# A change to a kernel

A Trainium2 kernel in raw Bass. Each change is traced through the code before it is run; then its result is given, and at the end why.

## The inputs

From the reference program:

~~~python
D_MODEL = 1024
BATCH = 1
SEQ = 256
DEPTH = 2
CTX_LEN = 256
GRID_W = 64
N_HEADS = 16
HEAD_DIM = D_MODEL // N_HEADS
D_FF = 2816
N_MIXERS = 2
NA_KH_MAX = 8
NA_KW = 16
NA_QC = 16
NA_KBW = 2 * NA_KW
CONV_W = 3
ROPE_BASE = 10000.0
N_MOD = 9
N_NA_LAYERS = (DEPTH + N_MIXERS - 1) // N_MIXERS
N_CONV_LAYERS = DEPTH // N_MIXERS
DN_ALPHA = (2.0 * DEPTH) ** 0.25
DN_BETA = (8.0 * DEPTH) ** -0.25
LN_EPS = 1e-6
N_META = 16
CHUNK = 128
PAD = CHUNK
ROPE_THETA = 10000.0
EPS = 1e-6
LB_FLOOR = 1e-30
RET_HEADS = 4
RET_DK = 128
RET_DV = 256
HG_HEADS = 8
HG_DK = 128
HG_DV = 128
DA_HEADS = 8
DA_DH = 64
DA_DV = 2 * DA_DH
N_BRANCH = 3
BRANCH_WIDTH = 1024
Q_BLOCK = 128
MASK_VALUE = -1e30
RET_QK_W = RET_HEADS * RET_DK
RET_V_W = RET_HEADS * RET_DV
HG_K_W = HG_HEADS * HG_DK
HG_V_W = HG_HEADS * HG_DV
DA_QK_W = DA_HEADS * 2 * DA_DH
DA_V_W = DA_HEADS * DA_DV
IN_WIDTH = sum(IN_SPLITS)
F32 = jnp.float32
_drawn_inputs = setup_inputs
def setup_inputs(seed=0):
    out = dict(first_inputs(seed))
    for name, value in second_inputs(seed + 1).items():
        if name != "x":
            out[name + "_2"] = value
    return out
def setup_inputs(seed=0):
    import zlib
    import numpy as np
    out = dict(_drawn_inputs(seed))
    spreads = {}
    factors = {'na_rpb': 26.951,
     'hg_lb_2': 13.119,
     'da_subln_g_2': 4.827,
     'norm_ffn_g_2': 2.842,
     'ffn_conv_b_2': 5.51,
     'norm_final_g_2': 8.114}
    for name, (base, spread) in spreads.items():
        noise = np.random.default_rng([zlib.crc32(name.encode()), seed]).standard_normal(out[name].shape)
        drawn = base * np.exp(spread * noise) if base else spread * noise
        out[name] = jnp.asarray(drawn.astype(out[name].dtype))
    for name, factor in factors.items():
        out[name] = (out[name] * factor).astype(out[name].dtype)
    return out
~~~

## The kernel

This version passes the check below. Parts that the changes do not touch are left out, as marked.

~~~python
from contextlib import ExitStack
import math
import numpy as np
import concourse.bass as bass
from concourse import mybir
F32 = mybir.dt.float32
F32R = mybir.dt.float32r
I32 = mybir.dt.int32
ALU = mybir.AluOpType
ACT = mybir.ActivationFunctionType
AX = mybir.AxisListType
P = 128
# ... lines 13 to 18 left out
N_META = 16
# ... lines 20 to 33 left out
GRID_W, GRID_H = 64, SEQ // 64
RH = 4
HH = 8
DH = 8
ALPHA = (2.0 * DEPTH) ** 0.25
EPS = 1e-6
IN_W = 13312
TURN = 4
CHUNKS = ((0, 128), (128, 128), (256, 16))
LEVELS = (1, 2, 4, 8, 16, 32, 64)
NEG = -1e30
COLS = {}
_at = 0
for _name, _n in (("c", 2 * KT), ("ada_b", DEPTH * 9 * KT), ("ln_g", DEPTH * 3 * KT), ("ln_b", DEPTH * 3 * KT),
                  ("mix_g", DEPTH * KT), ("ffn_g", DEPTH * KT), ("final_g", KT), ("sc_w", 3 * KT),
                  ("conv_w", DEPTH * 3 * 2 * FT), ("conv_b", DEPTH * 2 * FT), ("hg_lb", DEPTH * KT),
                  ("subln", DEPTH), ("lam", DEPTH * 4)):
    COLS[_name] = _at
    _at += _n
NCOL = _at
C1 = {"ident": 0, "rot": 128, "cos": 256, "sin": 512, "colmask": 768, "fold": 832}
NC1 = 840
C2 = {"rot_r": 0, "rot_d": 128, "cos_r": 256, "sin_r": 528, "cos_d": 800, "sin_d": 1072,
      "gap": 1344, "dmask": 2160, "reset": 2976, "levels": 3248}
NC2 = 3248 + 8 * 128
def rotation(half, width):
    r = np.zeros((P, P), np.float32)
    for base in range(0, P, width):
        for d in range(half):
            r[base + half + d, base + d] = -1.0
            r[base + d, base + half + d] = 1.0
    return r
def first_constants():
    out = np.zeros((P, NC1), np.float32)
    out[:, 0:128] = np.eye(P)
    out[:, C1["rot"]:C1["rot"] + P] = rotation(HD // 4, HD // 2)
    t = np.arange(SEQ)
    inv = 10000.0 ** (-np.arange(HD // 4) / (HD // 4))
    for p in range(P):
        d = p % HD
        pos = (t // GRID_W) if d < HD // 2 else (t % GRID_W)
        ang = pos * inv[d % (HD // 4)]
        out[p, C1["cos"]:C1["cos"] + SEQ] = np.cos(ang)
        out[p, C1["sin"]:C1["sin"] + SEQ] = np.sin(ang)
    for p in range(P):
        start = min(max(p % GRID_W - 8, 0), GRID_W - 16)
        row = np.full(GRID_W, NEG, np.float32)
        row[start:start + 16] = 0.0
        out[p, C1["colmask"]:C1["fold"]] = row
        if p % 32 < 2 * TURN:
            out[p, C1["fold"] + p % 32] = 1.0
    return out
def second_constants():
    out = np.zeros((P, NC2), np.float32)
    out[:, 0:P] = rotation(64, 128)
    out[:, P:2 * P] = rotation(32, 64)
    pos = np.arange(T2, dtype=np.float32)
    for key, dim in (("_r", 128), ("_d", 64)):
        inv = (np.float32(10000.0) ** (-np.arange(0, dim, 2, dtype=np.float32) / np.float32(dim))).astype(np.float32)
        ang = inv[np.arange(P) % (dim // 2)][:, None] * pos[None, :]
        out[:, C2["cos" + key]:C2["cos" + key] + T2] = np.cos(ang)
        out[:, C2["sin" + key]:C2["sin" + key] + T2] = np.sin(ang)
    for n, (t0, w) in enumerate(CHUNKS):
        k = t0 + np.arange(w)
        gap = pos[None, :] - k[:, None]
        out[:w, C2["gap"] + n * T2:C2["gap"] + (n + 1) * T2] = np.where(gap >= 0, gap, 1e6)
        if n == 2:
            gap = pos[None, :] - (T2 - 32 + np.arange(P) % 32)[:, None]
            w = P
        out[:w, C2["dmask"] + n * T2:C2["dmask"] + (n + 1) * T2] = np.where(-gap >= 0, 0.0, NEG)
    reset = np.ones(T2, np.float32)
    reset[[t0 for t0, _ in CHUNKS]] = 0.0
    out[:, C2["reset"]:C2["reset"] + T2] = reset
    i = np.arange(P)
    masks = [i[:, None] == i[None, :]]
    for s in LEVELS:
        same = (i[:, None] // (2 * s)) == (i[None, :] // (2 * s))
        masks.append(same & (i[:, None] % (2 * s) < s) & (i[None, :] % (2 * s) >= s))
    for n, m in enumerate(masks):
        out[:, C2["levels"] + n * P:C2["levels"] + (n + 1) * P] = m
# ... lines 114 to 119 stand in the diff
        steps.append(dict(name=name, units=units, src=src, layer=layer, t0=t0, T=T, kch=kch, unroll=unroll))
    def plain(ap, col0=0):
        v = ap.rearrange("(k p) n -> p k n", p=P)
        def src(u, k0, nk):
            n0 = (nk + 1) // 2
            return [(v[:, k0 + a:k0 + b, bass.ds(col0 + UW * u, UW)], slice(a, b), slice(0, UW))
                    for a, b in ((0, n0), (n0, nk))]
        return src
    def paired(ap, first, second):
        v = ap.rearrange("(k p) n -> p k n", p=P)
        def src(u, k0, nk):
            return [(v[:, k0:k0 + nk, bass.ds(at + P * u, P)], slice(0, nk), slice(x * P, (x + 1) * P))
                    for x, at in enumerate((first, second))]
        return src
    for layer in range(DEPTH):
        for r in range(3):
            T = T1 if (layer, r) == (0, 0) else SEQ
            if r != 1:
                half = 0 if r == 0 else 1
                add("glu", FT, paired(w["ffn_w_in"][layer, half], 0, F), layer, T=T, unroll=(layer, r) == (0, 0))
                add("res", 4, plain(w["ffn_w_out"][layer, half]), layer, T=T, kch=DEEP)
                steps[-1]["r"] = r
            elif layer == 0:
                add("v", 4, plain(w["na_w_qkv"][0], 2 * D), layer, T=T1)
                add("k", 4, plain(w["na_w_qkv"][0], D), layer, T=T1)
                steps[-1]["pairs"], steps[-1]["halves"] = {1: 0, 2: 1, 3: 2}, {u: u for u in range(4)}
                add("q", 4, plain(w["na_w_qkv"][0], 0), layer)
                steps[-1]["pairs"], steps[-1]["halves"] = {u: 3 + u for u in range(4)}, {u: 4 + u for u in range(4)}
                add("res", 4, plain(w["na_w_out"][0]), layer)
                steps[-1]["r"] = r
            else:
                add("cgate", 8, paired(w["sc_w_in"][0], D, 2 * D), layer)
                add("bgate", 4, plain(w["sc_w_in"][0], 0), layer)
                add("res", 4, plain(w["sc_w_out"][0]), layer)
                steps[-1]["r"] = r
            steps[-1]["norm"] = True
    for layer in range(DEPTH):
        w_in = w["w_in_2"][layer]
        for n, kinds in enumerate(((("store", 4, 0, 0), ("store", 4, 1024, 8), ("gate", 4, 2048, 16)),
                                   (("store", 4, 3072, 0), ("forget", 4, 4096, 8), ("store", 4, 5120, 24),
                                    ("gate", 4, 6144, 32)),
                                   (("store", 4, 9216, 16), ("store", 8, 7168, 0)))):
            for kind, units, at, tile in kinds:
                add(kind, units, plain(w_in, at), layer, T=T2, unroll=True)
                steps[-1]["tile"] = tile
                if kind == "gate":
                    steps[-1]["t0"] = needed(layer)
                steps[-1]["at"] = at
                steps[-1]["after_rms"] = at == 0
                steps[-1]["rope"] = {0: {1: (0, 1), 2: (2, 3), 3: (4, 5)}, 1024: {0: (6, 7)},
                                     7168: {u: (2 * u - 2, 2 * u - 1) for u in range(1, 8)}}.get(at, {})
                steps[-1]["values"] = {2048: 0, 6144: 1, 7168: 2}.get(at)
            steps[-1]["mixer"] = n
            add("mgate", 4, plain(w_in, 10240 + n * D), layer, t0=needed(layer), T=T2)
            steps[-1]["n"] = n
            steps[-1]["begun"] = 2
            add("branch", 4, plain(w["w_branch_2"][layer, n]), layer, t0=needed(layer), T=T2)
            steps[-1]["n"] = n
        add("add", 4, plain(w["w_out_2"][layer]), layer, t0=needed(layer), T=T2)
        steps[-1]["rms"] = ("ffn_g", layer)
        add("conv", FT, paired(w["w_ffn_in_2"][layer], 0, F), layer, t0=needed(layer), T=T2)
        steps[-1]["after_rms"] = True
        add("add", 4, plain(w["w_ffn_out_2"][layer]), layer, t0=needed(layer) and N_META, T=T2, kch=DEEP)
        steps[-1]["rms"] = ("mix_g", layer + 1) if layer + 1 < DEPTH else ("final_g", 0)
    U, S = 0, 0
    for s in steps:
        s["U0"], s["S0"] = U, S
        U += s["units"]
        S += s["units"] * len(s["kch"])
    return steps, S
def part_hosts():
    return [S0 + x * n // parts for S0, n, parts in ADA_HOSTS for x in range(parts)]
HOST = part_hosts()
def ada_parts(S):
    return [A for A in range(ADA_PARTS) if HOST[A] == S] if isinstance(S, int) else ()
def turn_host(t):
    return HOST[4 * TURN * t - 1]
RPB_W = 128
def two_block_kernel(nc, w, tokens, meta, cols_d, const1_d, const2_d, rpb_d, rpb_skew, out_d):
    steps, n_chunks = gemm_steps(w)
    ctx = ExitStack()
    with ctx:
# ... lines 202 to 214 left out
        R = Region(base)
# ... lines 216 to 219 left out
        X = R.take("X", [P, KT, T1])
# ... lines 221 to 229 left out
        dst = R.take("dst", [P, 4, 4])
# ... lines 231 to 275 left out
        A5.at = max(A5.at, e1_end)
        con2 = Region(arena // 32 * 32 - 4 * NC2 - 32).take("con2", [P, NC2])
        B = Region(common_end)
        H = B.take("H", [P, KT, T2])
# ... lines 280 to 284 left out
        Y = B.take("Y", [P, KT, T2])
# ... lines 286 to 291 left out
        MI = B.take("MI", [P, 24, T2])
# ... lines 293 to 322 left out
        s_free = sem("units_evacuated")
# ... lines 324 to 355 left out
        for s in steps:
            s["act0"], s["mid0"], s["hid0"], s["gb0"], s["part0"] = act, mid, hid, gb, parts
            s["wide"] = s["name"] in ("glu", "res") and s["T"] == SEQ
            act += (2 if s["name"] == "glu" and s["wide"] else ACTS.get(s["name"], 0)) * s["units"]
            mid += (2 if s["name"] == "glu" and s["wide"] else MIDS.get(s["name"], 0)) * s["units"]
            parts += (3 if s["name"] == "res" and s["wide"] else 0)
            hid += HIDS.get(s["name"], 0) * s["units"]
# ... lines 363 to 377 left out
        def behind(eng, s, split, epilogue, second=None, between=None, after=None, ahead_of=None):
# ... lines 379 to 396 left out
            if not s.get("begun"):
# ... lines 398 to 410 left out
        for A in range(ADA_PARTS):
            before = previous(A)
            due = HOST[before] + 4 if before is not None else {PSG: 47, PRS: 47, TAIL: 71}.get(part_slot[A], 1)
# ... lines 414 to 435 left out
        def bank(p, j, n=1):
            return PS[:, 2 * p + j:2 * p + j + n, :]
# ... lines 438 to 441 left out
        def keep_busy(pe, n, bank=2):
            for _ in range(n):
                nc.tensor.matmul(PS[:, bank, 0:2 * P].rearrange("p (a t) -> p a t", a=2), ones[:], bc(ident, 2),
# ... lines 445 to 447 left out
        def ones_sum(dst, src, n):
            for k in range(n):
                last = nc.tensor.matmul(dst, ones[:], src[:, k, :], start=(k == 0), stop=(k == n - 1))
# ... lines 451 to 459 left out
        def gate_room(s, n):
            if s["name"] == "gate" and s["tile"] == 16:
                return MI[:, bass.ds(16 + n, 2), :]
# ... lines 463 to 554 left out
        def head_rdev(n, half):
            if n == 0:
                return MJ[:, 2 * half:2 * half + 2, :]
            return (MJ[:, 0:8, :] if n == 1 else MI[:, 16:24, :])[:, 4 * half:4 * half + 4, :]
        def pair_rdev(n, v):
            if n == 0:
                return bc(MJ[:, v, :], 2)
            return (MJ[:, 0:8, :] if n == 1 else MI[:, 16:24, :])[:, 2 * v:2 * v + 2, :]
        def tail_logs(act, layer, n, half):
# ... lines 564 to 573 left out
            if half:
                last = nc.scalar.activation(MI[:, 16:24, SEQ:T2], PS[:, 6, 3 * P:4 * P].rearrange("p (h t) -> p h t", h=DH),
# ... lines 576 to 597 left out
        def values_pe(pe, s, n):
            t0, wd = CHUNKS[n]
            src = (MI[:, 8:16, :], MJ, MI[:, 16:24, :])[s["values"]]
# ... lines 601 to 614 left out
        def rope_pe(pe, s, tiles, freed):
# ... lines 616 to 618 left out
            for u in tiles:
                if first + u >= 2:
                    pe.wait_ge(s_rope1, first + u - 1)
                nc.tensor.matmul(PS[:, 6 + u % 2, 0:T2], rot, MI[:, u, :], start=True, stop=True).then_inc(s_rot, 1)
        def rope_dve(dve, s, tiles):
# ... lines 624 to 631 left out
            for u in tiles:
                dve.wait_ge(s_rope1, first + u + 1)
                dve.wait_ge(s_ropec, first + u + 1)
                nc.vector.tensor_tensor(MI[:, u, :], MI[:, u, :], EX[:, u % 2, :], ALU.add).then_inc(s_rope2, 1)
        def rope_pool(pool, s, n):
            first = rope_first(s)
            cos = cc("cos_d" if s["at"] == 7168 else "cos_r")
            for u in range(n):
                pool.wait_ge(s_rot, first + u + 1)
                nc.gpsimd.tensor_tensor(MI[:, u, :], MI[:, u, :], cos, ALU.mult).then_inc(s_ropec, 1)
        def ret_pe(pe, layer, U_end, early):
# ... lines 643 to 646 left out
            for u in range(3 * RH):
# ... lines 648 to 651 left out
                nc.tensor.matmul(PS[0:wd, ret_bank(u), 0:T2 - t0], MI[:, 4 + h, t0:t0 + wd], MI[:, h, t0:T2],
                                 start=True, stop=True).then_inc(s_rs, 1)
            def square_sum(h):
                pe.wait_ge(s_osq, hh0 + h + 1)
                ones_sum(PS[:, (2, 3, 0, 1)[h], 0:T2], MI[:, 8 + 2 * h:10 + 2 * h, :], 2).then_inc(s_oms, 1)
# ... lines 657 to 676 left out
        def ret_act(act, layer, early_split, early_gate):
            for h in range(RH):
                act.wait_ge(s_oev, evac_first(layer, 0) + h + 1)
                b = ret_out_bank(h)
                nc.scalar.activation(MI[:, 8 + 2 * h:10 + 2 * h, :], PS[:, b:b + 2, 0:T2],
# ... lines 682 to 701 left out
        def ret_dve(dve, link, layer, early_split, early_gate):
# ... lines 703 to 712 left out
            for h in range(RH):
                dve.wait_ge(s_o, hh0 + h + 1)
                b = ret_out_bank(h)
                nc.vector.tensor_tensor(EX[:, 2 * h:2 * h + 2, :], PS[:, b:b + 2, 0:T2],
                                        MI[:, 16 + 2 * h:18 + 2 * h, :], ALU.mult).then_inc(s_oev, 1)
# ... lines 718 to 738 left out
            nc.tensor.matmul(PS[:, 6, 0:2], ones[:], sm("t0")[:, 0:2], start=True, stop=True).then_inc(s_lams, 1)
# ... lines 740 to 744 left out
            nc.vector.tensor_tensor(sm("t0")[:, 0:2], cols[:, lp:lp + 4:2], cols[:, lp + 1:lp + 4:2],
                                    ALU.mult).then_inc(s_lamp, 1)
# ... lines 747 to 758 left out
        def da_pe(pe, s, U_end, early):
# ... lines 760 to 764 left out
            def scores(u):
# ... lines 766 to 770 left out
                if n < 2:
                    for m in range(2):
                        r = slice(64 * m, 64 * m + 64)
                        last = nc.tensor.matmul(PS[:, b + m, 0:w_], MI[r, h, n * P:(n + 1) * P], MI[r, 8 + h, 0:w_],
                                                start=True, stop=True)
                else:
                    for x in range(4):
                        for m in range(2):
                            r = slice(64 * m, 64 * m + 64)
                            last = nc.tensor.matmul(PS[32 * x:32 * x + 32, b + m, 0:T2],
                                                    MI[r, 4 * h + x, T2 - 32:T2], MI[r, 8 + 4 * h + x, :],
# ... lines 782 to 810 left out
            def head_sums(x):
                pe.wait_ge(s_osq, hh0 + 2 * x + 2)
                nc.tensor.matmul(PS[:, 2 + x, :].rearrange("p (h t) -> p h t", h=2), ones[:],
                                 MI[:, 16 + 2 * x:18 + 2 * x, 0:SEQ], start=True, stop=True).then_inc(s_oms, 1)
# ... lines 815 to 832 left out
            nc.tensor.matmul(PS[:, 6, 3 * P:4 * P].rearrange("p (h t) -> p h t", h=DH), ones[:], MI[:, 16:24, SEQ:T2],
                             start=True, stop=True).then_inc(s_oms, 1)
        def da_act(act, layer, early_split, early_gate):
# ... lines 836 to 844 left out
            for t in range(DU + 7):
# ... lines 846 to 856 left out
                if 2 <= t < DU + 2:
                    u = t - 2
                    act.wait_ge(s_dx, u0 + u + 1)
                    for m in range(2):
                        e = MJ[:, 2 * (u % 4) + m, 0:da_width(u)]
                        last = nc.scalar.activation(e, e, ACT.Exp, bias=dst[:, u % 4, m:m + 1], scale=-1.0,
                                                    accum_out=dst[:, u % 4, 2 + m:3 + m])
                    last.then_inc(s_de, 1)
                if t >= 7 and DA[t - 7][1] == 1:
# ... lines 866 to 869 left out
                    nc.scalar.activation(MI[:, 16 + h, :], PS[:, da_bank(h), 0:T2], ACT.Square).then_inc(s_osq, 1)
# ... lines 871 to 892 left out
        def da_dve(dve, link, s, early_split, early_gate):
            layer = s["layer"]
            u0 = DU * layer
            for t in range(DU + 4):
                if t == 0:
                    rope_dve(dve, s, (14, 15))
                if 3 <= t < DU + 3:
# ... lines 900 to 902 left out
                    st = dst[:, u % 4, :]
# ... lines 904 to 911 left out
                if 1 <= t <= DU:
# ... lines 913 to 918 left out
                    for m in range(2):
                        last = nc.vector.tensor_tensor_reduce(MJ[:, 2 * (u % 4) + m, 0:w_],
                                                              PS[:, 2 * (u % 2) + m, 0:w_], mask,
                                                              -(64 ** -0.5), -NEG, ALU.add, ALU.min,
                                                              dst[:, u % 4, m:m + 1])
# ... lines 924 to 936 left out
        Q_, CBT, K_ = MI[:, 0:8, :], MI[:, 8:16, :], MI[:, 16:24, :]
# ... lines 938 to 1246 left out
                last = nc.vector.scalar_tensor_tensor(ST[:, 1, f], ST[:, 0, f], sm("t0")[:, h:h + 1],
                                                      PS[:, h // 4, (h % 4) * P:(h % 4 + 1) * P],
                                                      ALU.mult, ALU.add)
# ... lines 1250 to 1396 left out
                    link(nc.vector.tensor_tensor(sm("t0"), a0, a1, ALU.max))
# ... lines 1398 to 1480 left out
        def _(sp):
# ... lines 1482 to 1485 left out
            def load(dst, loaded, parts):
                for src, ks, ns in parts:
                    sp.dma_start(dst[:, ks, ns], src).then_inc(loaded, 16)
            def load_ada(dst, loaded, n, c):
                for x, src in enumerate(ada_src(n, c)):
                    d = dst[:, 2 * x:2 * x + 2, :].rearrange("p a n -> p (a n)")
# ... lines 1492 to 1530 left out
        def _(pe):
# ... lines 1532 to 1561 left out
                    pe.wait_ge(s_mod0, 1)
                if pairs_done[0]:
                    pe.wait_ge(s_nr1, pairs_done[0])
                turns_done[0] = t + 1
                ada_fold().then_inc(s_adacols, 1)
            def ada_fold():
                for j in range(4):
                    last = nc.tensor.matmul(PS[:, COL_BANK, 2 * TURN * j:2 * TURN * (j + 1)],
                                            adarow[:, j * P:(j + 1) * P], con1[:, C1["fold"]:C1["fold"] + 2 * TURN],
                                            start=True, stop=True)
                return last
            pe.wait_ge(s_sc4, 3)
            for n in (0, 2, 1, 3):
                if n == 1:
                    pe.wait_ge(s_tokens, 48)
                    pe.wait_ge(s_row0, 1)
                    ada_fold().then_inc(s_col0, 1)
                for c in range(4):
                    ada_part(n, c)
            def early_chunk(s, x):
                u, c = divmod(x, 2)
                S, b = s["S0"] + x, early_bank(s["n"], u)
                pe.wait_ge(s_low, S + 5)
                if c == 0 and u and s["n"] == 1:
                    pe.wait_ge(s_logits, s["layer"] + 1)
                elif c == 0:
                    pe.wait_ge(s_free, s["U0"] + u + (2 if s["n"] == 1 else 1))
                for j in range(2):
                    for k in range(4):
                        wh, wl = high[:, x, k, j * P:(j + 1) * P], low[:, x, k, j * P:(j + 1) * P]
                        xh, xl = NHh[:, 4 * c + k, s["t0"]:T2], NHl[:, 4 * c + k, s["t0"]:T2]
                        out = PS[:, b + j, s["t0"]:T2]
                        nc.tensor.matmul(out, wh, xh, start=(c == 0 and k == 0), stop=False)
                        nc.tensor.matmul(out, wh, xl, start=False, stop=False)
                        last = nc.tensor.matmul(out, wl, xh, start=False, stop=(c == 1 and k == 3))
                last.then_inc(s_chunk, 1)
            def early_piece(s, i):
                f, c = divmod(i, 2)
                u, j = divmod(f, 2)
                x = 2 * u + c
                pe.wait_ge(s_low, s["S0"] + x + 5)
                if c == 0 and f:
                    pe.wait_ge(s_fill, 4 * s["layer"] + f)
                for k in range(4):
                    wh, wl = high[:, x, k, j * P:(j + 1) * P], low[:, x, k, j * P:(j + 1) * P]
                    xh, xl = NHh[:, 4 * c + k, s["t0"]:T2], NHl[:, 4 * c + k, s["t0"]:T2]
                    out = PS[:, 6, s["t0"]:T2]
                    nc.tensor.matmul(out, wh, xh, start=(c == 0 and k == 0), stop=False)
                    nc.tensor.matmul(out, wh, xl, start=False, stop=False)
                    last = nc.tensor.matmul(out, wl, xh, start=False, stop=(c == 1 and k == 3))
                if j:
                    last.then_inc(s_chunk, 1)
                elif c:
                    last.then_inc(s_filled, 1)
            for n_step, s in enumerate(steps):
                name, T, t0 = s["name"], s["T"], s["t0"]
                if name == "res" and s["layer"] == 0 and s["r"] == 1:
                    pe.wait_ge(s_no_low, KT)
                if name in ("glu", "q", "k", "v", "cgate"):
                    mh, ml = XH, XL
                elif name == "res":
                    mh, ml = (XH, XL) if (s["layer"] == 0 and s["r"] == 1) else (GH, GL)
                elif name in ("store", "gate", "forget", "mgate", "conv"):
                    mh, ml = NHh, NHl
                elif name == "branch":
                    mh, ml = OH, OL
                elif name == "add":
                    mh, ml = (NHh, NHl) if len(s["kch"]) == 2 else (G2H, G2L)
                def rows_ready(u, c, k_end):
                    if not rolled(s) and u:
                        return
                    if name == "branch":
                        pe.wait_ge(s_tail_low, pair_first(s["layer"], s["n"]) + 2 * c + 2)
                    if s.get("after_rms"):
                        pe.wait_ge(s_rxl, 2 * rmss + c - 1)
                    if len(s["kch"]) > 2:
                        pe.wait_ge(s_hl, s["hid0"] + 2 - FT + k_end)
                    if name == "add" and len(s["kch"]) == 2:
                        pe.wait_ge(s_yl, 2 * s["layer"] + c + 1)
                    if name == "res" and s["r"] == 1 and s["layer"]:
# ... lines 1642 to 1647 stand in the diff
                        if c == 0:
                            pe.wait_ge(s_free, s["U0"] + u + 1)
                            if name == "mgate" and s["n"] == 2 and u == 3:
                                pe.wait_ge(s_oln, half_first(s["layer"], 2) + 1)
                        slot = (slot0 + c) % NSLOT
                        for j in range(2):
                            if isinstance(S, int) and S + c == 0 and j == 1:
                                ada_columns(0)
                            out = bank(p, j)[:, :, t0:T].rearrange("p a n -> p (a n)")
                            for k in range(nk):
                                if name in ("glu", "v", "cgate") and (rolled(s) or not u) and j == 0 and k % 2 == 0:
                                    pe.wait_ge(s_xl, 4 * norms + (k0 + k) // 2 + 1)
                                wh = high[:, slot, k, j * P:(j + 1) * P]
                                wl = low[:, slot, k, j * P:(j + 1) * P]
                                xh, xl = mh[:, k0 + k, t0:T], ml[:, k0 + k, t0:T]
                                begin, end = k0 + k == 0, c == len(kch) - 1 and k == nk - 1
                                if wide(s, u):
                                    two = bank(p, j).rearrange("p a (x n) -> p (a x) n", x=2)
                                    both = (XX if mh is XH else GG)[:, :, k0 + k, 0:T]
                                    if begin:
                                        nc.tensor.matmul(two, wh, both, start=True, stop=False)
                                        last = nc.tensor.matmul(out, wl, xh, start=False, stop=False)
                                    else:
                                        nc.tensor.matmul(out, wl, xh, start=False, stop=False)
                                        last = nc.tensor.matmul(two, wh, both, start=False, stop=end)
                                    continue
                                nc.tensor.matmul(out, wh, xh, start=begin, stop=False)
                                nc.tensor.matmul(out, wh, xl, start=False, stop=False)
                                last = nc.tensor.matmul(out, wl, xh, start=False, stop=end)
                        last.then_inc(s_chunk, 1)
                        for A in ada_parts(S + c):
                            ada_part(ADA_FIRST + A // 4, A % 4)
                        if not rolled(s) and c == 0 and u in s.get("pairs", ()):
                            na_rope_pe(pe, s["pairs"][u])
                        if not rolled(s) and c == 1 and u in s.get("halves", ()):
                            na_values_pe(pe, s["halves"][u])
                def sum_pair(v):
                    pe.wait_ge(s_acc, 5 * (norms + 1))
                    nc.tensor.matmul(PS[:, SUM_BANK, 0:T], ones[:], row_acc(T), start=True, stop=False)
                    pe.wait_ge(s_free, s["U0"] + v + 3)
                    return ones_pair(SUM_BANK, X, T, v)
                U_end, nch = s["U0"] + s["units"], len(s["kch"])
                if rolled(s):
                    with pe.Fori(0, s["units"] // 2) as i:
                        for p in range(2):
                            gemm_unit(2 * i + p, p, s["S0"] + nch * (2 * i + p), slot_of(s, p, 0))
                else:
                    if s.get("norm") and norms == 0:
                        pe.wait_ge(s_ones, 1)
                    for u in range(s.get("begun", 0), s["units"]):
                        gemm_unit(u, u % 2, s["S0"] + nch * u, slot_of(s, u % 2, 0))
                        if s["U0"] + u - 1 in turn_unit:
                            ada_columns(turn_unit.index(s["U0"] + u - 1))
                        if s.get("at") == 9216 and u == 1:
                            lambda_pe(pe, s["layer"])
                        if s.get("at") == 7168 and u == 0:
                            pe.wait_ge(s_lame, s["layer"] + 1)
                        if s.get("values") is not None and u < 3:
                            values_pe(pe, s, u)
                        if u in s.get("rope", ()):
                            rope_pe(pe, s, s["rope"][u], s["U0"] + u + 2)
                if s.get("norm"):
                    sum_pair(3).then_inc(s_sum, 1)
                    keep_busy(pe, 3)
                    if norms == 0:
                        pe.wait_ge(s_mod, sum(U is None or U + 1 < U_end for U in turn_unit))
                    for v in range(4):
                        pe.wait_ge(s_sq, 4 * norms + v + 1)
                        last = ones_pair(VAR_BANK, TQ, T, v)
                    last.then_inc(s_var, 1)
                    norms += 1
                    keep_busy(pe, 4)
                    pe.wait_ge(s_rdev, norms)
                    keep_busy(pe, 6)
                    if norms == 6:
                        for v in range(4):
                            rms_pe_pair(pe, rmss, v)
                        rmss += 1
                        keep_busy(pe, 5)
                        pe.wait_ge(s_rrd, rmss)
                        keep_busy(pe, 5)
                if s.get("rms"):
# ... lines 1730 to 1749 left out
        def _(act):
# ... lines 1751 to 1769 left out
            def residual_rows(m, T):
                for k in range(KT):
                    if m < 5 and k % 4 == 0:
                        act.wait_ge(s_std, 2 * m + k // 4 + 1)
                    dst = X[:, k, 0:T] if m < 5 else H[:, k, N_META:T2]
                    nc.scalar.activation(dst, TC[:, k, 0:T], ACT.Identity, bias=sm("xb")[:, k:k + 1],
# ... lines 1776 to 1806 left out
            for n_step, s in enumerate(steps):
                name, T = s["name"], s["T"]
                def epilogue(u, p):
                    U = s["U0"] + u
                    done = s["S0"] + len(s["kch"]) * (u + 1) + 4
                    if name == "glu" and wide(s, u):
                        act.wait_ge(s_chunk, done)
                        ps = bank(p, 0, 2).rearrange("p a (x n) -> p a x n", x=2)
                        nc.scalar.copy(gate_sums(p), ps[:, :, 1, :]).then_inc(s_act, 1)
                    elif name == "glu":
                        act.wait_ge(s_hl, s["hid0"] + u + 1)
                        act.wait_ge(s_chunk, done)
                        nc.scalar.activation(SG[:, p:p + 1, 0:T], bank(p, 0)[:, :, 0:T],
                                             ACT.Sigmoid).then_inc(s_act, 1)
                    elif name == "cgate":
                        act.wait_ge(s_chunk, done)
                        act.wait_ge(s_free, U + 1)
                        nc.scalar.copy(SG[:, p:p + 1, 0:T], bank(p, 0)[:, :, 0:T]).then_inc(s_act, 1)
                    elif name in ("gate", "mgate"):
                        act.wait_ge(s_chunk, done)
                        room = merge_room(s["n"], u) if name == "mgate" else gate_room(s, 2 * u)
                        nc.scalar.activation(room, bank(p, 0, 2)[:, :, 0:T],
                                             ACT.Sigmoid).then_inc(s_act, 1)
                    elif name == "forget":
                        act.wait_ge(s_chunk, done)
                        ps = bank(p, 0, 2)[:, :, 0:T]
                        nc.scalar.activation(MI[:, bass.ds(8 + 2 * u, 2), :], ps, ACT.Sigmoid).then_inc(s_act, 1)
                        nc.scalar.activation(MI[:, bass.ds(16 + 2 * u, 2), :], ps, ACT.Sigmoid,
                                             scale=-1.0).then_inc(s_act, 1)
                    elif name == "conv":
# ... lines 1837 to 1839 left out
                        for j in range(2):
                            ft = FT * j + u
                            nc.scalar.activation(CB[:, 2 * p + j:2 * p + j + 1, :], bank(p, j)[:, :, 0:T], ACT.Identity,
# ... lines 1843 to 1881 left out
                def after(u):
                    if s.get("at") == 9216 and u == 2:
                        lambda_act(act, s["layer"])
                    if s.get("values") is not None and u < 3:
                        values_act(act, s, u)
                    if s.get("at") == 5120:
# ... lines 1888 to 1894 left out
                    level_exps(act, s["layer"], 0)
                if s.get("norm"):
# ... lines 1897 to 1922 left out
                if s.get("rms"):
# ... lines 1924 to 1939 left out
        def _(dve):
# ... lines 1941 to 2018 left out
            def ada_biased(t, panels):
# ... lines 2020 to 2022 left out
                for c in range(2):
                    dst = mod[:, c, at].rearrange("p (x j) -> p x j", j=4)
                    last = nc.vector.tensor_tensor(dst[:, panels], parts[:, c, panels], bias[:, panels], ALU.add)
# ... lines 2026 to 2046 left out
            split_low(1, 1, 4)
            ada_modulation(0)
            dve.wait_ge(s_mod, 1)
            first_columns(1)
            modulated(1, X, T1)
            x_low(0, 1, T1)
            for S in range(2, NSLOT):
                split_low(S, S, 4)
            def early_low(x, s):
                split_low(s["S0"] + NSLOT + x, x, 4)
            def early_free(u, s):
                if s["n"] == 2:
                    dve.wait_ge(s_fill, 4 * s["layer"] + 2 * u + 2)
                else:
                    dve.wait_ge(s_act, s["act0"] + u + 1)
                dve.wait_ge(s_free, s["U0"] + u + 2)
                dve.sem_inc(s_free, 1)
            for n_step, s in enumerate(steps):
                name, T = s["name"], s["T"]
                if name == "cgate":
                    nc.vector.memset(UP[:, :, 0:SEQ + 2:SEQ + 1], 0.0)
                def epilogue(u, p):
                    U = s["U0"] + u
                    done = s["S0"] + len(s["kch"]) * (u + 1) + 4
                    if name == "glu" and wide(s, u):
                        sums = gate_sums(p)
                        dve.wait_ge(s_act, s["act0"] + 2 * u + 1)
                        nc.vector.tensor_tensor(sums, sums, bank(p, 0, 2)[:, :, 0:T], ALU.add).then_inc(s_free, 1)
                    elif name == "glu":
                        glu_hidden(u, p)
                    elif name == "res":
                        dve.wait_ge(s_chunk, done)
                        if u == 0:
                            dve.wait_ge(s_res, KT * (norms + 1))
                        if wide(s, u):
                            for j in range(2):
                                x = X[:, 2 * u + j:2 * u + j + 1, 0:T]
                                last = nc.vector.scalar_tensor_tensor(x, bank(p, j)[:, :, T:2 * T],
                                                                      smcol("gate", 2 * u + j, 0), x,
                                                                      ALU.mult, ALU.add)
                            last.then_inc(s_added, 1)
                            dve.wait_ge(s_added, s["part0"] + u + 1)
                        for j in range(2):
                            for c in range(T // SEQ):
                                t = slice(c * SEQ, (c + 1) * SEQ)
                                x = X[:, bass.ds(2 * u + j, 1), t]
                                last = nc.vector.scalar_tensor_tensor(x, bank(p, j)[:, :, t],
                                                                      smcol("gate", 2 * u + j, c), x,
                                                                      ALU.mult, ALU.add)
                        last.then_inc(s_free, 1)
                    elif name in ("q", "k", "v"):
                        dve.wait_ge(s_chunk, done)
                        ps = bank(p, 0, 2)[:, :, 0:T]
                        tiles = bass.ds(2 * u, 2)
                        if name == "q":
                            nc.vector.tensor_scalar(NQ[:, tiles, :], ps, HD ** -0.5, None, ALU.mult).then_inc(s_free, 1)
                        else:
                            nc.vector.tensor_copy((NK if name == "k" else NVT)[:, tiles, :], ps).then_inc(s_free, 1)
                    elif name == "cgate":
                        f = bass.ds(u, 1)
                        dve.wait_ge(s_act, s["act0"] + u + 1)
                        nc.vector.tensor_tensor(UP[:, f, 1:SEQ + 1], SG[:, p:p + 1, 0:T],
                                                bank(p, 1)[:, :, 0:T], ALU.mult).then_inc(s_free, 1)
                        dve.wait_ge(s_free, U + 3)
                        for tap in range(3):
                            w_tap = col("sc_w", tap * KT + u)
                            x = UP[:, f, tap:tap + SEQ]
                            if tap == 0:
                                ins = nc.vector.tensor_scalar(CV[:, f, :], x, w_tap, None, ALU.mult)
                            else:
                                ins = nc.vector.scalar_tensor_tensor(CV[:, f, :], x, w_tap, CV[:, f, :],
                                                                     ALU.mult, ALU.add)
                            ins.then_inc(s_mid, 1)
                            dve.wait_ge(s_mid, s["mid0"] + 3 * u + tap + 1)
                    elif name == "bgate":
                        dve.wait_ge(s_chunk, done)
                        dve.wait_ge(s_hl, s["hid0"] + u + 1)
                        nc.vector.tensor_tensor(SG[:, p, :].rearrange("p (a t) -> p a t", a=2),
                                                CV[:, bass.ds(2 * u, 2), :],
                                                bank(p, 0, 2)[:, :, 0:T], ALU.mult).then_inc(s_free, 1)
# ... lines 2127 to 2133 stand in the diff
                        nc.vector.tensor_tensor(d, d, bank(p, 0, 2)[:, :, 0:T], ALU.mult).then_inc(s_free, 1)
                    elif name in ("forget", "mgate"):
                        n = 2 if name == "forget" else 1
                        dve.wait_ge(s_act, s["act0"] + n * (u + 1))
                        dve.wait_ge(s_free, U + 2)
                        dve.sem_inc(s_free, 1)
                        if name == "forget":
                            hg_gates(dve, link, s["layer"], 2 * u)
                    elif name == "branch":
                        dve.wait_ge(s_chunk, done)
                        f = slice(2 * u, 2 * u + 2)
                        ps = bank(p, 0, 2)[:, :, 0:T]
                        room = merge_room(s["n"], u)
                        dst = room if s["n"] else Y[:, f, :]
                        nc.vector.tensor_tensor(dst, room, ps, ALU.mult).then_inc(s_free, 1)
                        if s["n"]:
                            dve.wait_ge(s_free, U + 3)
                            nc.vector.tensor_tensor(Y[:, f, :], Y[:, f, :], room, ALU.add).then_inc(s_yadd, 1)
                    elif name == "add":
                        dve.wait_ge(s_chunk, done)
                        f = bass.ds(2 * u, 2)
                        nc.vector.tensor_tensor(H[:, f, :], H[:, f, :], bank(p, 0, 2)[:, :, 0:T],
                                                ALU.add).then_inc(s_free, 1)
                    elif name == "conv":
                        for j in range(2):
                            ft = FT * j + u
                            ps = bank(p, j)
                            dve.wait_ge(s_act, s["act0"] + 3 * u + j + 1)
                            for tap in (1, 0):
                                sh = 2 - tap
                                c = CB[:, 2 * p + j:2 * p + j + 1, sh:T2]
                                ins = nc.vector.scalar_tensor_tensor(
                                    c, ps[:, :, 0:T2 - sh], col("conv_w", (3 * s["layer"] + tap) * 2 * FT + ft), c,
                                    ALU.mult, ALU.add)
                                if tap == 1:
                                    ins.then_inc(s_mid, 1)
                                    dve.wait_ge(s_mid, s["mid0"] + 4 * u + (1, 3)[j])
                                else:
                                    ins.then_inc(s_mid if j == 0 else s_free, 1)
                def second(u, p):
                    if name == "glu" and wide(s, u):
                        sg, sums = SG[:, p:p + 1, 0:T], gate_sums(p)
                        dve.wait_ge(s_act, s["act0"] + 2 * u + 2)
                        nc.vector.tensor_tensor(sg, sg, sums[:, 0:1, :], ALU.mult).then_inc(s_mid, 1)
                        dve.wait_ge(s_mid, s["mid0"] + 2 * u + 1)
                        nc.vector.tensor_tensor(sg, sg, sums[:, 1:2, :], ALU.mult).then_inc(s_mid, 1)
                    elif name == "conv":
                        dve.wait_ge(s_act, s["act0"] + 3 * u + 3)
                        nc.vector.tensor_tensor(SG2[:, p:p + 1, :], SG2[:, p:p + 1, :], CB[:, 2 * p:2 * p + 1, :],
                                                ALU.mult).then_inc(s_mid, 1)
                        dve.wait_ge(s_mid, s["mid0"] + 4 * u + 4)
                        dve.wait_ge(s_hl, s["hid0"] + u + 1)
                        nc.vector.tensor_tensor(SG2[:, 2 + p:3 + p, :], SG2[:, p:p + 1, :],
                                                CB[:, 2 * p + 1:2 * p + 2, :], ALU.mult).then_inc(s_gb, 1)
                def glu_hidden(u, p):
                    sg = SG[:, p:p + 1, 0:T]
                    dve.wait_ge(s_act, s["act0"] + u + 1)
                    nc.vector.tensor_tensor(sg, sg, bank(p, 0)[:, :, 0:T], ALU.mult).then_inc(s_mid, 1)
                    dve.wait_ge(s_mid, s["mid0"] + u + 1)
                    nc.vector.tensor_tensor(sg, sg, bank(p, 1)[:, :, 0:T], ALU.mult).then_inc(s_free, 1)
                between = None
                if name == "gate" and s["tile"] == 32:
                    def between():
                        hg_cumulate(dve, link, s["layer"])
                        right_exponents(dve, s["layer"], 0)
                def rotate(u):
                    if u in s["pairs"]:
                        na_rope_dve(dve, s["pairs"][u])
                def after(u):
                    if s["S0"] <= HOST[-1] + 8:
                        ada_turns(s["U0"] + u)
                    if s.get("at") == 9216 and u == 0:
                        lambda_products(s["layer"])
                    if s.get("at") == 9216 and u == 3:
                        lambda_dve(dve, link, s["layer"])
                    if u in s.get("rope", ()):
                        rope_dve(dve, s, s["rope"][u])
                    if s.get("at") == 6144 and u == 2:
                        hg_first_key_log(dve, s["layer"])
                    if name == "k" and u:
# ... lines 2214 to 2224 left out
                if s.get("norm"):
# ... lines 2226 to 2257 left out
                if s.get("rms"):
# ... lines 2259 to 2273 left out
        def _(pool):
# ... lines 2275 to 2308 left out
                    nc.gpsimd.tensor_tensor(acc, before, X[:, k, 0:s["T"]], ALU.add).then_inc(s_acc, 1)
# ... lines 2310 to 2317 left out
            for s in steps:
                U_end = s["U0"] + s["units"]
                if s.get("norm"):
                    add_rows(s, norms)
                    norms += 1
                if s.get("rms"):
# ... lines 2324 to 2349 left out
                if s.get("at") == 0:
                    rope_pool(pool, s, 8)
                if s.get("at") == 7168:
# ... lines 2353 to 2355 left out
                if s.get("mixer") == 1:
# ... lines 2357 to 2389 left out
~~~

## The check

Each version is built for the chip and then run in the instruction-level simulator with its race detector on. The run must end, and the outputs must be finite and agree with the reference within bounds. A version can fail by a data race, a semaphore race, a deadlock, NaN or inf, wrong values, a read of memory that it has not written, or a refusal by the build. The simulator fills memory that was never written with NaN and refuses most reads of bytes that still belong to an earlier tile.

## Change 1, to the kernel above

~~~diff
--- before.py
+++ after.py
@@ -114,6 +114,9 @@
     return out
 def needed(layer):
     return 0 if layer + 1 < DEPTH else N_META - 2
+def first_column(s, u):
+    queries = {0: 2, 3072: 4, 7168: 4}.get(s.get("at"), 0)
+    return needed(s["layer"]) if queries and u < queries else s["t0"]
 def gemm_steps(w):
     steps = []
     def add(name, units, src, layer=0, t0=0, T=SEQ, kch=SHALLOW, unroll=False):
@@ -1642,6 +1645,7 @@
                         pe.wait_ge(s_hl, s["hid0"] + 2 * c)
                 def gemm_unit(u, p, S, slot0):
                     kch = s["kch"]
+                    t0 = first_column(s, u)
                     for c, (k0, nk) in enumerate(kch):
                         pe.wait_ge(s_low, S + c + 5)
                         rows_ready(u, c, k0 + nk)
@@ -2127,7 +2131,10 @@
                     elif name == "store":
                         dve.wait_ge(s_chunk, done)
                         dst = MJ[:, bass.ds(2 * u, 2), :] if s["tile"] == 24 else MI[:, bass.ds(s["tile"] + 2 * u, 2), :]
-                        nc.vector.tensor_copy(dst, bank(p, 0, 2)[:, :, 0:T]).then_inc(s_free, 1)
+                        at = first_column(s, u)
+                        if at and s["at"] == 0 and u == 0:
+                            nc.vector.memset(MI[:, 0:4, 0:at], 0.0)
+                        nc.vector.tensor_copy(dst[:, :, at:T], bank(p, 0, 2)[:, :, at:T]).then_inc(s_free, 1)
                     elif name == "gate":
                         dve.wait_ge(s_act, s["act0"] + u + 1)
                         d = gate_room(s, 2 * u)
~~~

### Trace

1. The hunks in order.
 - A new helper `first_column(s, u)` uses `needed(layer)`: 0 for layer 0, 14 for layer 1. It applies to units 0-1 of the step at 0, 0-3 at 3072 and 0-3 at 7168.
 - `gemm_unit` gets a local `t0`, which narrows matmul columns in `PS` and in the moving rows.
 - The `store` epilogue copies columns `at:T` only. For layer 1, at 0, u = 0 it adds a DVE memset of `MI[:, 0:4, 0:14]`. No semaphore count changes.

2. Does a symbolic `u` reach `u < queries`? The comparison runs only when `queries` is nonzero. Those steps are added with `unroll=True`, and their `u` is already tested in Python (`u in s.get("rope", ())`). Steps without "at" look up None and get 0, so they keep `s["t0"]`. "begun" and `early_chunk` belong to mgate, whose start stays 14. Closed.

3. PSUM. Layer 1, at 0, u = 0: the output is `bank(0, j)[:, :, 14:272]`, 258 columns, with xh `NHh[:, k, 14:272]` also 258. The first matmul has start=True and the rest add to the same columns. The Trainium skill's PSUM page says the start flag clears the written bits of the whole bank over those quadrants and leaves the bytes. The DVE copy reads 14:272 from both banks. u = 2 gives t0 = 0, a full key write that starts its own group. Gates at 2048 already use start 14 and read 0:T, so older finite bytes in columns 0:14 are all they meet.

4. Are the narrowed tiles really queries?
 - Retention: `MI[:, 4 + h, t0:t0 + wd]` is stationary and `MI[:, h, t0:T2]` moving, so tiles 0-3 index output columns. `gap` is pos minus k, so columns are queries. Units 0-1 fill tiles 0-3. Right.
 - At 3072: `Q_` is `MI[:, 0:8, :]`, filled by four units; keys come from the forget step. Right.
 - At 7168: stationary is `MI[r, h, n * P:...]`, moving is `MI[r, 8 + h, 0:w_]`. `dmask` is zero where pos <= the row's token, so rows are queries, tiles 0-7. Units 4-7 (tiles 8-15) stay full. Right.

5. Are outputs 0..13 of layer 1 used? gate, mgate, branch, `add` and conv start at 14 there. conv taps reach two back, so token 16 needs 14. A query column touches only its own token's output; key and value tiles are complete. The printed mean squares (`ones_sum`) sum partitions per column, so nothing spreads across tokens.

6. Who writes columns 0:14 before they are read?
 - At 0: tiles 0-3 from the memset, tiles 4-7 from full copies. The rotation of zero is zero, and scores are zero. Would the logarithm see 0? `EPS` exists, but the bias line is left out.
 - At 3072: tiles 0-7 keep earlier finite contents.
 - At 7168: they keep what the hg mixer left; its printed factors are products of finite numbers. The softmax subtracts through `bias=dst[...]`, the row's reduced min, so each exponent is at most 0. The hg lines are mostly left out, but no printed line makes an inf.

7. Is the memset ordered? It follows `dve.wait_ge(s_chunk, done)`, with both chunks of unit 0 complete. Those waited for `s_rxl` at both halves, that is, after layer 0's last add and its RMS. It touches tiles 2-3 one unit earlier than the copy did, yet their layer 0 readers precede that add. The copy writes disjoint columns. It has no increment of its own: rope at u = 1 waits on `freed` = U0 + 3, which the u = 0 copy supplies, since unit u opens at U0 + u + 1 with two pairs of banks initially free. The skill's TensorE page calls the Vector queue strict FIFO, and the code's `last.then_inc` groups rest on the same completion order. Pool waits `s_rot`, then DVE waits `s_ropec`. Closed.

8. Columns left unwritten at 3072 and 7168: can a read overtake their old writer? The DVE copy still sits where it did and had to follow every access to these bytes in layer 0's identical shape. Rope reads wait for that copy through `s_free`, so the chain holds. A middle unit, at 7168 u = 2, writes tiles 4-5 columns 14:272, and increments once as before.

9. Operands: memset on float32 SBUF and a strided 2 x 258 copy out of PSUM are legal for Vector. No space grows.

10. No failing place emerged. The riskiest access is the rope and score read of `MI[:, 0:8, 0:14]` at 7168, holding leftovers; it is closed by per-token separation and `needed(layer)` on later steps. A pass is forecast, with slight doubt over unprinted hg lines.

Verdict before the run: it passes the check (chance of passing: 86 in 100).

### Result

The version passed the check. It also gave the right result on a Trainium2 chip.

## Why change 1 passed

A near version read memory that it had not written, or went out of bounds:

~~~text
RuntimeError: Attempt to read data for sbuf tensor MI_102 (id: 59) accessed memory that's potentially conflicting with
  - G2L_113 (line 217, 
~~~

From that version to this one:

~~~diff
--- before.py
+++ after.py
@@ -2133,4 +2133,6 @@
                         dst = MJ[:, bass.ds(2 * u, 2), :] if s["tile"] == 24 else MI[:, bass.ds(s["tile"] + 2 * u, 2), :]
                         at = first_column(s, u)
+                        if at and s["at"] == 0 and u == 0:
+                            nc.vector.memset(MI[:, 0:4, 0:at], 0.0)
                         nc.vector.tensor_copy(dst[:, :, at:T], bank(p, 0, 2)[:, :, at:T]).then_inc(s_free, 1)
                     elif name == "gate":
~~~

`first_column` leaves 14 columns of layer 1's query tiles unwritten by the projection. That is harmless for the results, since those columns serve only tokens before 14, and the layer 1 steps that gate, merge or use the mixers' outputs start at `needed(layer)` or, for the last `add`, at `N_META`. The reads are the delicate part: `rope_pe` and `rope_pool` still read `MI[:, u, :]` at full width.

The step at 0 could most easily have broken. `MI` shares bytes with another tensor, and the near version's message names it: a read of `MI_102` meets bytes that potentially conflict with `G2L_113`. G2L holds the low half of the hidden rows that layer 0's last `add` consumed. The near version differs only by lacking `nc.vector.memset(MI[:, 0:4, 0:at], 0.0)`. So the conflicting bytes lie in tiles 0 to 3, columns 0 to 13; the message names neither the tile nor the reading instruction, which is likely the rotation's. The memset gives these bytes to MI before the copy's increment of `s_free`, for which `rope_pe` waits.

At 3072 and 7168 no memset is needed: in layer 1, tiles 0 to 7 already have all columns written through MI, 0 to 3 by memset, copy and rotation, and 4 to 7 by full copies. The simulator's message sets the deciding rule: most reads must not meet another tensor's bytes.

The trace in hindsight. The forecast was right. Step 6 decided it, with "tiles 0-3 from the memset, tiles 4-7 from full copies", though no step names the overlap of MI with G2L that makes the memset necessary.

Step 5 is false in "gate, mgate, branch, `add` and conv start at 14 there": layer 1's last `add` has `t0=needed(layer) and N_META`, which is 16; only the `w_out_2` add starts at 14.

Step 10 is false in "The riskiest access is the rope and score read of `MI[:, 0:8, 0:14]` at 7168": the near run shows the exposed bytes are those the memset covers, tiles 0 to 3 at the step at 0.

Step 6's finite leftovers and unresolved logarithm rested on left-out lines; the pass settles both for the tested inputs.

To carry over. When a write is narrowed to the useful columns but its readers keep full width, check for each skipped byte whether the same tensor wrote it since an overlapping tensor last used that memory. Check the first such step of the layer apart from the later ones.
